# A change to a kernel

A Trainium2 kernel in raw Bass. Each change is traced through the code before it is run; then its result is given, and at the end why.

## The inputs

From the reference program:

~~~python
D_MODEL = 1024
BATCH = 1
SEQ = 4096
DEPTH = 1
CHUNK = 64
MIX_WIDTH = D_MODEL
POOL_WIDTH = MIX_WIDTH // 2
ATTN_WIDTH = MIX_WIDTH - POOL_WIDTH
POOL_WINDOWS = (2, 4, 8, 16)
N_POOL_GROUPS = len(POOL_WINDOWS)
POOL_GROUP_DIM = POOL_WIDTH // N_POOL_GROUPS
HEAD_DIM = 64
N_HEADS = ATTN_WIDTH // HEAD_DIM
LEFT_CHUNKS = 8
BAND = (LEFT_CHUNKS + 1) * CHUNK
MAX_REL = 64
N_REL = 2 * MAX_REL + 1
IN_PROJ_WIDTH = 2 * POOL_WIDTH + 4 * ATTN_WIDTH
EPS = 1e-6
MASK_VALUE = -1e30
kernel_name = "hybrid_pool_chunkattn_block"
_drawn_inputs = setup_inputs
def setup_inputs(seed: int = 0) -> dict:
    key = jax.random.key(seed)
    ks = jax.random.split(key, 9)
    x = jax.random.normal(ks[0], (BATCH, SEQ, D_MODEL), jnp.float32)
    norm_gain = 1.0 + 0.02 * jax.random.normal(ks[1], (DEPTH, D_MODEL), jnp.float32)
    w_in = jax.random.normal(ks[2], (DEPTH, D_MODEL, IN_PROJ_WIDTH), jnp.float32) * D_MODEL ** -0.5
    pool_w = jax.random.normal(ks[3], (DEPTH, N_POOL_GROUPS, POOL_GROUP_DIM, POOL_GROUP_DIM), jnp.float32) * POOL_GROUP_DIM ** -0.5
    pool_scale = 1.0 + 0.02 * jax.random.normal(ks[4], (DEPTH, POOL_WIDTH), jnp.float32)
    rel_bias = 0.5 * jax.random.normal(ks[5], (DEPTH, N_HEADS, N_REL), jnp.float32)
    w_out = jax.random.normal(ks[6], (DEPTH, MIX_WIDTH, D_MODEL), jnp.float32) * MIX_WIDTH ** -0.5
    final_norm_gain = 1.0 + 0.02 * jax.random.normal(ks[7], (D_MODEL,), jnp.float32)
    return {"x": x, "norm_gain": norm_gain, "w_in": w_in, "pool_w": pool_w,
            "pool_scale": pool_scale, "rel_bias": rel_bias, "w_out": w_out,
            "final_norm_gain": final_norm_gain}
def setup_inputs(seed=0):
    import zlib
    import numpy as np
    out = dict(_drawn_inputs(seed))
    spreads = {}
    factors = {'norm_gain': 5.269, 'pool_scale': 8.0, 'rel_bias': 4.543, 'final_norm_gain': 2.862}
    for name, (base, spread) in spreads.items():
        noise = np.random.default_rng([zlib.crc32(name.encode()), seed]).standard_normal(out[name].shape)
        drawn = base * np.exp(spread * noise) if base else spread * noise
        out[name] = __import__('jax').numpy.asarray(drawn.astype(out[name].dtype))
    for name, factor in factors.items():
        out[name] = (out[name] * factor).astype(out[name].dtype)
    return out
~~~

## The kernel

This version passes the check below. Parts that the changes do not touch are left out, as marked.

~~~python
import math
from contextlib import ExitStack
import concourse.bass as bass
from concourse import mybir
F32 = mybir.dt.float32
F16 = mybir.dt.float16
BF16 = mybir.dt.bfloat16
ALU = mybir.AluOpType
ACT = mybir.ActivationFunctionType
P = 128
SEQ, D = 4096, 1024
KT = D // P
POOL, ATTN, DH, HEADS = 512, 512, 64, 8
WINDOWS = (2, 4, 8, 16)
GROUPS = len(WINDOWS)
CHUNK, MAX_REL = 64, 64
N_REL = 2 * MAX_REL + 1
EPS = 1e-6
NEG = -1e30
MASK = 61440.0
WS = 64.0
YS = 1.0 / 16
PS = 16.0
PT = 512
PTILES = SEQ // PT
PBLK = PT // P
HIST = 16
GORDER = (3, 2, 1, 0)
AT = 256
ATILES = SEQ // AT
RING = 6
VRING = 8
NKT = ATTN // P
CHUNKS_LOOPED = 2
GROUP_BLOCKS = (((0, 0, 1), (1, 0, 2), (5, 1, 1)), ((2, 0, 2), (3, 0, 2)), ((4, 0, 2),))
GROUP_AT = (0, 512, 1024)
GROUP_BIAS = ((384, 128, 0), (256, 128, 128), (0, 256, 0))
EXT = 2 * P + 512
def at_least(eng, sem, n):
    if not isinstance(n, int) or n > 0:
        eng.wait_ge(sem, n)
def place(i, j):
    for g, blocks in enumerate(GROUP_BLOCKS):
        c = GROUP_AT[g]
        for bi, j0, n in blocks:
            if bi == i and j0 <= j < j0 + n:
                return c + (j - j0) * P
            c += n * P
    raise ValueError
def build(nc, x, norm_gain, w_in, pool_w, pool_scale, rel_fwd, rel_rev, w_out, final_gain, out):
# ... lines 51 to 54 left out
    h_dram = nc.dram_tensor("h_split", (ATILES, P, 2 * KT * AT), F16, kind="Internal").ap()
    r_dram = nc.dram_tensor("residual", (SEQ // P, P, D), F32, kind="Internal").ap()
    rel_dram = nc.dram_tensor("rel_rows", (2, HEADS, EXT), F32, kind="Internal").ap()
    bq_dram = nc.dram_tensor("bias_by_query", (HEADS, P, 640), F32, kind="Internal").ap()
    bk_dram = nc.dram_tensor("bias_by_key", (HEADS, P, 256), F32, kind="Internal").ap()
    ctx = ExitStack()
    with ctx:
        def sb(stack, name, shape, dt):
            return stack.enter_context(nc.sbuf_tensor(name, shape, dt))
        def sem(name):
            return ctx.enter_context(nc.semaphore(name))
        psum = [ctx.enter_context(nc.psum_tensor(f"bank{i}", [P, 512], F32)) for i in range(6)]
        wide = ctx.enter_context(nc.psum_tensor("bank67", [P, 1024], F32))
# ... lines 68 to 105 left out
        S = {n: sem("p_" + n) for n in names}
# ... lines 107 to 115 left out
        STARTUP = len(chunks)
        def staged(n):
            whole = (wa_h if n < 8 else wa_l)[:, 2 * (n % 8):2 * (n % 8) + 2, :]
            return whole.rearrange("p a n -> p (a n)").bitcast(F32)
        def steps_before(t, k):
            done = sum(3 + g + 1 for g in GORDER[:k])
            total = sum(3 + g + 1 for g in GORDER)
            if isinstance(t, int) and t == 0:
                return done + 2 * k
            return total * t + 2 * GROUPS + done
# ... lines 126 to 128 left out
        def transposed(t, b):
            return op if isinstance(t, int) and t == 1 and b in (1, 3) else tr
        def p_phase_pe(pe):
# ... lines 132 to 168 left out
            def project(t, more=True):
                pe.wait_ge(S["xtl_done"], 2 * PBLK * t + 2 * PBLK)
                for k, g in enumerate(GORDER):
                    for what in range(2):
# ... lines 173 to 182 left out
                        for kt in range(KT):
# ... lines 184 to 187 left out
                            mm = nc.tensor.matmul(bank[:, :], wl, hT[:, 0, kt, :], start=False, stop=(kt == KT - 1))
                        mm.then_inc(S["g_mm" if what else "v_mm"], 1)
            def output(t, ts, b):
                n = PBLK * t + b
                if b == 0:
                    pe.wait_ge(S["yl_done"], GROUPS * t + GROUPS)
                    if ts == 0:
                        pe.wait_ge(S["w_lo"], 2 * GROUPS + NKT)
                for n2 in range(2):
                    if b > 0 or (isinstance(t, int) and t == PTILES - 1):
                        pe.wait_ge(S["r_done"], 2 * n - 1 + n2)
                    for kt in range(NKT):
                        yh = yp_h[:, ts % 2, kt, b * P:(b + 1) * P]
                        yl = yp_l[:, ts % 2, kt, b * P:(b + 1) * P]
                        for part, w in ((yh, wot_h), (yh, wot_l), (yl, wot_h)):
                            mm = nc.tensor.matmul(op[n2], part, w[:, kt, n2 * 512:(n2 + 1) * 512],
                                                  start=(kt == 0 and w is wot_h and part is yh),
                                                  stop=(kt == NKT - 1 and part is yl))
                mm.then_inc(S["op_mm"], 1)
# ... lines 207 to 230 left out
        def p_phase_act(act):
            def copy_transposed(k):
                for half in range(2):
                    act.wait_ge(S["fold_t"], 2 * k + half + 1)
                    at_least(act, S["fold_mm"], 2 * (k - 1))
                    nc.scalar.activation(wvT[:, k % 2, half * 512:(half + 1) * 512], op[half],
                                         ACT.Copy).then_inc(S["fold_copied"], 1)
# ... lines 238 to 251 left out
            def split_hi_looped(t, i):
                act.wait_ge(w_loaded[i], 16 * t + 16)
                nc.scalar.activation(wa_h[:, CHUNKS_LOOPED * t + i, :], wst[:, i, :, :].rearrange("p k n -> p (k n)"),
                                     ACT.Copy, scale=WS).then_inc(S["w_hi"], 1)
            def square(t, b):
                n = PBLK * t + b
                act.wait_ge(x_loaded[b % 2], 16 * (2 * t + b // 2 + 1))
                at_least(act, S["ms_done"], n - 1)
                at_least(act, S["ss_done"], n)
                nc.scalar.activation(junk[:, :], xin[:, b % 2, :], ACT.Square, scale=D ** -0.5,
                                     accum_out=stat[:, b % 2:b % 2 + 1]).then_inc(S["ss_done"], 1)
# ... lines 263 to 284 left out
            def y_hi(t, ts, k):
                m = GROUPS * t + k
                act.wait_ge(S["y_done"], m + 1)
                nc.scalar.activation(yp_h[:, ts % 2, GORDER[k], :], vb[:, k % 2, HIST:],
                                     ACT.Copy).then_inc(S["yh_done"], 1)
            def tile(t, ts, more=True, before=True):
                value(t, 0)
                if more:
# ... lines 293 to 334 left out
        def p_phase_dve(dve):
# ... lines 336 to 351 left out
            def split_lo_looped(t, i):
                c = CHUNKS_LOOPED * t + i
                dve.wait_ge(S["w_hi"], STARTUP + 1 + c)
                nc.vector.scalar_tensor_tensor(
                    out=wa_l[:, c, :], in0=wst[:, i, :, :].rearrange("p k n -> p (k n)"), scalar=WS,
                    in1=wa_h[:, c, :], op0=ALU.mult, op1=ALU.subtract).then_inc(S["w_lo"], 1)
# ... lines 358 to 374 left out
            def pool(t, k):
# ... lines 376 to 380 left out
                def link(ins):
                    ins.then_inc(S["step_done"], 1)
                    step[0] = step[0] + 1
                    return step[0]
# ... lines 385 to 418 left out
                nc.vector.scalar_tensor_tensor(
                    out=v[:, HIST:], in0=other, scalar=psc[:, g:g + 1], in1=sig[:, :],
                    op0=ALU.mult, op1=ALU.mult).then_inc(S["y_done"], 1)
            def residual(t, b):
                n = PBLK * t + b
                dve.wait_ge(S["op_mm"], n + 1)
                dve.wait_ge(xres_loaded[b % 2], 16 * (2 * t + b // 2 + 1))
                for n2 in range(2):
                    cols = slice(n2 * 512, (n2 + 1) * 512)
                    nc.vector.scalar_tensor_tensor(
                        out=xres[:, b % 2, cols], in0=op[n2], scalar=1.0 / (WS * YS), in1=xres[:, b % 2, cols],
                        op0=ALU.mult, op1=ALU.add).then_inc(S["r_done"], 1)
            def tile(t, more=True, before=True):
                pool(t, 0)
                if more:
# ... lines 434 to 484 left out
        def p_phase_pool(pool):
            def rstd(t, b):
                n = PBLK * t + b
                s = b % 2
                pool.wait_ge(S["ss_done"], n + 1)
                at_least(pool, S["xn_done"], n - 1)
                nc.gpsimd.tensor_tensor(stat[:, 2 + s:3 + s], stat[:, s:s + 1], eps[:, :], ALU.add).then_inc(S["ms_done"], 1)
                pool.wait_ge(S["ms_done"], n + 1)
                nc.gpsimd.tensor_tensor(stat[:, 4 + s:5 + s], stat[:, 2 + s:3 + s], pow_half[:, :],
                                        ALU.pow).then_inc(S["rstd_done"], 1)
            def y_lo(t, ts, k):
                m = GROUPS * t + k
                pool.wait_ge(S["yh_done"], m + 1)
                if ts == 0 and k == 0:
                    pool.wait_ge(S["ext_stored"], 16)
                nc.gpsimd.tensor_tensor(yp_l[:, ts % 2, GORDER[k], :], vb[:, k % 2, HIST:],
                                        yp_h[:, ts % 2, GORDER[k], :], ALU.subtract).then_inc(S["yl_done"], 1)
# ... lines 502 to 519 left out
            pool.wait_ge(S["consts"], 2)
            for g, w in enumerate(WINDOWS):
                for c in range(w - 1):
                    nc.gpsimd.memset(inv_count[:, g, c:c + 1], 1.0 / (c + 1))
                ins = nc.gpsimd.memset(inv_count[:, g, w - 1:], 1.0 / w)
            ins.then_inc(S["consts"], 1)
            for b in range(PBLK):
                rstd(0, b)
            tile(0, 0)
            with pool.Fori(0, (PTILES - 2) // 2) as it:
# ... lines 530 to 534 left out
        def p_phase_sp(sp):
# ... lines 536 to 545 left out
            def load_chunk_looped(t, i):
                c = CHUNKS_LOOPED * t + i
                if not (isinstance(t, int) and t == 0):
                    sp.wait_ge(S["w_lo"], STARTUP + c - 1)
                start = (c + 2 * GROUPS) * P
                src = win_v[:, :, bass.ds(start, P)]
                sp.dma_start(wst[:, i, :, :], src).then_inc(w_loaded[i], 16)
            def load_x(t, b):
                n = PBLK * t + b
                at_least(sp, S["xn_done"], n - 1)
                sp.dma_start(xin[:, b % 2, :], x_blk[n]).then_inc(x_loaded[b % 2], 16)
            def load_res(t, b):
                n = PBLK * t + b
                if isinstance(n, int) and n < 2:
                    sp.wait_ge(S["fold_mm"], 2 * GROUPS)
                else:
                    sp.wait_ge(r_stored[b % 2], 16 * (2 * t + b // 2))
                sp.dma_start(xres[:, b % 2, :], x_blk[n]).then_inc(xres_loaded[b % 2], 16)
            def store_res(t, b):
                n = PBLK * t + b
                sp.wait_ge(S["r_done"], 2 * n + 2)
                sp.dma_start(r_dram[n], xres[:, b % 2, :]).then_inc(r_stored[b % 2], 16)
            def store_h(t):
                sp.wait_ge(S["xtl_done"], 2 * PBLK * t + 2 * PBLK)
                for half in range(2):
                    sp.dma_start(h_dram[2 * t + half].rearrange("p (a n) -> p a n", a=2 * KT),
                                 hT[:, :, :, half * AT:(half + 1) * AT].rearrange("p s k n -> p (s k) n")
                                 ).then_inc(S["h_stored"], 16)
            def stores(t, more=True):
                for b in range(PBLK):
                    store_res(t, b)
                    if more or b < 2:
                        load_res(t if b < 2 else t + 1, (b + 2) % PBLK)
            def tile(t, more=True, before=True):
                if more:
                    load_x(t + 1, 0)
# ... lines 582 to 584 left out
                if more:
                    load_x(t + 1, 2)
                    load_x(t + 1, 3)
                if before:
                    stores(t - 1)
                if more:
# ... lines 591 to 611 left out
            sp.wait_ge(S["ext_stored"], 16)
            for r, (dst, width) in enumerate(((bq_dram, 640), (bk_dram, 256))):
                sp.dma_start(dst, bass.AP(rel_dram.tensor, r * HEADS * EXT + P - 1, [[EXT, HEADS], [-1, P], [1, width]])
                             ).then_inc(S["bias_stored"], 16)
            tile(0, before=False)
            with sp.Fori(0, PTILES - 2) as it:
                tile(it + 1)
# ... lines 619 to 654 left out
        names = """inputs_used phase v_ones k_ones mask_rows bias_q_loaded bias_k_loaded mask_done fg_loaded h_loaded
            unit_mm unit_hi unit_done moved_k moved_q
            max_mm max_done m16_done mrow_mm mrow_done st_mm bias_done exp_done ph_done pl_done
            pv_mm rc_done ya_done yt_mm yth_done ytl_done ss_done ms_done rstd_done fin_done""".split()
        A = {n: sem("a_" + n) for n in names}
# ... lines 660 to 665 left out
        KSCALE, QSCALE = 1 / WS, 1 / (WS * math.sqrt(DH))
        YSCALE = YS * 0.5 / WS
        LAST = ATILES - 1
        def ring(t, i):
            return (2 * t - 4 + i) % RING
        def vring(t, i):
            return (2 * t - 4 + i) % VRING
        def first_block(t):
            return max(0, 4 - 2 * t)
        def groups(t):
            found = []
            for g, blocks in enumerate(GROUP_BLOCKS):
                have = [b for b in blocks if b[0] >= first_block(t)]
                if have:
                    found.append((g, have))
            return found
        def seq(t, h, k):
            n = len(groups(t))
            if t == 0:
                return n * h + k
            return HEADS * 3 * t - HEADS + n * h + k
        def span(g, have):
            cols = [(place(i, j0) - GROUP_AT[g], n * P) for i, j0, n in have]
            return cols[0][0], cols[-1][0] + cols[-1][1]
        FIRST = {"q": 0, "v": 4, "g": 6, "k": 8, "o": 12}
        def unit(kind, t, i):
            at = t if kind != "o" else t + 1
            before = 12 * at + 4 * max(0, at - 1)
            if kind == "o" and t == LAST:
                return before + i
            return before + FIRST[kind] + i
        def turned(kind, t, i):
            return 12 * t + FIRST[kind] + i
        def fill(h):
            if h < 4:
                return [("q", h, 0, 10), ("q", h, 10, 24)]
            return [("v", (h - 4) // 2, 12 * (h % 2), 12 * (h % 2) + 5), ("v", (h - 4) // 2, 12 * (h % 2) + 5, 12 * (h % 2) + 12)]
        def a_phase_pe(pe):
            def part(kind, t, i, first, last):
                n = unit(kind, t, i)
                bank = pja[n % 2]
                if first == 0:
                    if kind == "q" and i == 0:
                        pe.wait_ge(A["h_loaded"], 16 * t + 16)
                    if n >= 2:
                        pe.wait_ge(A["unit_done"], n - 1)
                for m in range(first, last):
                    kt, p = m // 3, m % 3
                    if kind in "qk":
                        c = i + (4 if kind == "k" else 0)
                        w = (wa_l if p == 2 else wa_h)[:, c, kt * P:(kt + 1) * P]
                        mm = nc.tensor.matmul(bank[:, 0:AT], w, hT2[:, 1 if p == 1 else 0, kt, :],
                                              start=(m == 0), stop=(m == 23))
                    else:
                        c = 12 if kind == "g" else 8
                        w = (wa_l if p == 1 else wa_h)[:, c:c + 4, kt * P:(kt + 1) * P]
                        mm = nc.tensor.matmul(bank[:, :].rearrange("p (c n) -> p c n", c=4),
                                              hT2[:, 1 if p == 2 else 0, kt, i * P:(i + 1) * P], w,
                                              start=(m == 0), stop=(m == 23))
                if last == 24:
                    mm.then_inc(A["unit_mm"], 1)
            def output(t, i, first=0, last=12):
                j, n2 = i // 2, i % 2
                n = unit("o", t, i)
                bank = pja[n % 2]
                if first == 0:
                    if j == 0:
                        pe.wait_ge(A["ytl_done"], 2 * t + 1)
                    else:
                        pe.wait_ge(A["ytl_done"], 2 * t + 2)
                    pe.wait_ge(A["unit_done"], n - 1)
                for m in range(first, last):
                    kt, p = m // 3, m % 3
                    yh = (yT_l if p == 2 else yT_h)[:, kt, j * P:(j + 1) * P]
                    w = (wob_l if p == 1 else wob_h)[:, kt, n2 * 512:(n2 + 1) * 512]
                    mm = nc.tensor.matmul(bank[:, :], yh, w, start=(m == 0), stop=(m == 11))
                if last == 12:
                    mm.then_inc(A["unit_mm"], 1)
            def maxima(t, h, j):
                if t == 0 and h == 0 and j == 0:
                    pe.wait_ge(A["phase"], 3)
                    pe.wait_ge(A["v_ones"], 1)
                    pe.wait_ge(A["k_ones"], 1)
                if h == 0 and j == 0:
                    pe.wait_ge(A["moved_k"], 96 * t + 96)
                    pe.wait_ge(A["moved_q"], 96 * t + 96)
                    if t > 0:
                        pe.wait_ge(A["ytl_done"], 2 * t)
                n = 2 * HEADS * t + 2 * h + j
                if n > 0:
                    pe.wait_ge(A["max_done"], n)
                c = max(0, first_block(t) - j) * P
                while c < 640:
                    i = j + c // P
                    run = 1
                    while (c + run * P < 640 and (c + run * P) % 512 and ring(t, i + run) == ring(t, i) + run):
                        run += 1
                    r = ring(t, i)
                    mm = nc.tensor.matmul(wide[:, c:c + run * P], qs[:, h, j * P:(j + 1) * P],
                                          ks[:, h, r * P:(r + run) * P], start=True, stop=True)
                    c += run * P
                mm.then_inc(A["max_mm"], 1)
            def max_rows(t, h):
                pe.wait_ge(A["m16_done"], HEADS * t + h + 1)
                if t > 0 or h > 0:
                    pe.wait_ge(A["mrow_done"], HEADS * t + h)
                if h == 0 and t > 0:
                    pe.wait_ge(A["ytl_done"], 2 * t)
                for j in range(2):
                    mm = nc.tensor.matmul(tra[:, j * P:(j + 1) * P], m16[:, h % 2, j:j + 1].to_broadcast([P, P]),
                                          ident16[:, :], start=True, stop=True)
                mm.then_inc(A["mrow_mm"], 1)
            def scores(t, h, k):
                g, have = groups(t)[k]
                n = seq(t, h, k)
                bank = sta[n % 2]
                if n >= 2:
                    pe.wait_ge(A["exp_done"], n - 1)
                if k == 0:
                    pe.wait_ge(A["mrow_done"], HEADS * t + h + 1)
                for i, j0, w in have:
                    r = ring(t, i)
                    c = place(i, j0) - GROUP_AT[g]
                    dst = bank[:, c:c + w * P]
                    qcols = slice(j0 * P, (j0 + w) * P)
                    nc.tensor.matmul(dst, ks[:, h, r * P:(r + 1) * P], qs[:, h, qcols], start=True, stop=False)
                    if i >= 2:
                        mm = nc.tensor.matmul(dst, kl[0:DH + 1, h, r * P:(r + 1) * P], qm[0:DH + 1, h, qcols],
                                              start=False, stop=True)
                        continue
                    for j in range(j0, j0 + w):
                        rows = P if i == j else DH + 1
                        mm = nc.tensor.matmul(bank[:, c + (j - j0) * P:c + (j - j0 + 1) * P],
                                              kl[0:rows, h, r * P:(r + 1) * P],
                                              qm[0:rows, h, j * P:(j + 1) * P], start=False,
                                              stop=(j == j0 + w - 1))
                mm.then_inc(A["st_mm"], 1)
# ... lines 803 to 817 left out
            def branch_transposes(t, j):
                bank = tra if j == 0 else wide
                pe.wait_ge(A["ya_done"], 2 * HEADS * t + 2 * HEADS)
                if j == 1:
                    pe.wait_ge(A["max_done"], 2 * HEADS * (t + 1))
                else:
                    pe.wait_ge(A["mrow_done"], HEADS * (t + 1))
                for q in range(NKT):
                    mm = nc.tensor.transpose(bank[:, q * P:(q + 1) * P], y[:, j, q * P:(q + 1) * P], ident[:, :])
                mm.then_inc(A["yt_mm"], 1)
            def boundary(t):
                part("g", t, 0, 0, 24)
                if t > 0:
                    values(t - 1, HEADS - 1)
                part("g", t, 1, 0, 24)
                if t > 0:
                    for j in range(2):
                        branch_transposes(t - 1, j)
                for i in range(4):
                    part("k", t, i, 0, 24)
                if t == 0:
                    for j in range(2):
                        maxima(t, 0, j)
                    max_rows(t, 0)
                    return
                output(t - 1, 0)
                output(t - 1, 1)
                output(t - 1, 2, 0, 6)
                maxima(t, 0, 0)
                output(t - 1, 2, 6, 12)
                output(t - 1, 3, 0, 5)
                maxima(t, 0, 1)
                output(t - 1, 3, 5, 12)
                max_rows(t, 0)
            def heads(t):
                for h in range(HEADS):
                    last = len(groups(t)) - 1
                    fillers = [(kind, t + 1, i, a, b) for kind, i, a, b in fill(h)] if t < LAST else []
                    for k in range(last):
                        scores(t, h, k)
                        if h + 1 < HEADS:
                            maxima(t, h + 1, k)
                        if fillers:
                            part(*fillers.pop(0))
                    if last == 1:
                        if h + 1 < HEADS:
                            maxima(t, h + 1, 1)
                        if fillers:
                            part(*fillers.pop(0))
                    scores(t, h, last)
                    if h + 1 < HEADS:
                        max_rows(t, h + 1)
                    if h > 0:
                        values(t, h - 1)
            pe.wait_ge(A["inputs_used"], 5)
            for i in range(4):
                part("q", 0, i, 0, 24)
            for i in range(2):
                part("v", 0, i, 0, 24)
            for t in range(ATILES):
                boundary(t)
                heads(t)
            values(LAST, HEADS - 1)
            for j in range(2):
                branch_transposes(LAST, j)
            for i in range(4):
                output(LAST, i)
        def a_phase_act(act):
            def unit_hi(kind, t, i):
                n = unit(kind, t, i)
                act.wait_ge(A["unit_mm"], n + 1)
                bank = pja[n % 2]
                if kind in "qk":
                    which = 1 if kind == "q" else 0
                    if i == 0 and t > 0:
                        act.wait_ge(A["moved_q" if which else "moved_k"], 96 * t)
                    ins = nc.scalar.activation(nat[:, which, 0, i, :], bank[:, 0:AT], ACT.Copy,
                                               scale=QSCALE if which else KSCALE)
                elif kind == "v":
                    r = vring(t, 4 + i)
                    ins = nc.scalar.activation(v_h[:, r, :, 0:DH], bank[:, :].rearrange("p (h d) -> p h d", h=HEADS),
                                               ACT.Copy, scale=1 / WS)
                else:
                    if i == 1:
                        act.wait_ge(A["unit_done"], unit("g", t, 0) + 1)
                    elif t > 1:
                        act.wait_ge(A["ss_done"], 2 * (t - 1))
                    ins = nc.scalar.activation(sig2[:, :], bank[:, :], ACT.Tanh, scale=0.5 / WS)
                ins.then_inc(A["unit_hi"], 1)
            def branch_hi(t, j):
                bank = tra if j == 0 else wide
                act.wait_ge(A["yt_mm"], 2 * t + j + 1)
                nc.scalar.activation(yT_h[:, :, j * P:(j + 1) * P],
                                     bank[:, 0:512].rearrange("p (k n) -> p k n", k=NKT),
                                     ACT.Copy, scale=YSCALE).then_inc(A["yth_done"], 1)
            def max_row(t, h):
                if t == 0 and h == 0:
                    act.wait_ge(A["mask_rows"], 5)
                act.wait_ge(A["mrow_mm"], HEADS * t + h + 1)
                nc.scalar.activation(qm[DH:DH + 1, h, :], tra[DH:DH + 1, 0:AT], ACT.Copy).then_inc(A["mrow_done"], 1)
            def exponential(t, h, k):
                g, have = groups(t)[k]
                n = seq(t, h, k)
                s = n % 2
                a, b = span(g, have)
                act.wait_ge(A["bias_done"], n + 1)
                if n >= 2:
                    act.wait_ge(A["pl_done"], n - 1)
                nc.scalar.activation(p32[:, s, a:b], sta[s][:, a:b], ACT.Exp).then_inc(A["exp_done"], 1)
                act.wait_ge(A["exp_done"], n + 1)
                if k == 0 and not (t == 0 and h < 2):
                    act.wait_ge(A["pv_mm"], HEADS * t + h - 1)
                c = GROUP_AT[g]
                nc.scalar.activation(p_h[:, h % 2, c + a:c + b], p32[:, s, a:b], ACT.Copy).then_inc(A["ph_done"], 1)
            def square(t, j):
                n = 2 * t + j
                act.wait_ge(A["unit_done"], unit("o", t, 2 * j + 1) + 1)
                if n > 0:
                    act.wait_ge(A["ss_done"], n)
                if t > 0:
                    act.wait_ge(A["ms_done"], n - 1)
                nc.scalar.activation(sig2[:, :].bitcast(BF16), res[:, j, :], ACT.Square, scale=D ** -0.5,
                                     accum_out=stat[:, 8 + j:9 + j]).then_inc(A["ss_done"], 1)
            def boundary(t):
                unit_hi("g", t, 0)
                unit_hi("g", t, 1)
                if t > 0:
                    for j in range(2):
                        branch_hi(t - 1, j)
                for i in range(4):
                    unit_hi("k", t, i)
                max_row(t, 0)
            def heads(t):
                for h in range(HEADS):
                    last = len(groups(t)) - 1
                    for k in range(last):
                        exponential(t, h, k)
                    if t < LAST:
                        for kind, i, a, b in fill(h):
                            if b == 24:
                                unit_hi(kind, t + 1, i)
                    if h + 1 < HEADS:
                        max_row(t, h + 1)
                    exponential(t, h, last)
                    if t > 0 and h < 2:
                        square(t - 1, h)
            act.wait_ge(A["inputs_used"], 5)
            for i in range(4):
                unit_hi("q", 0, i)
            for i in range(2):
                unit_hi("v", 0, i)
            for t in range(ATILES):
                boundary(t)
                heads(t)
            for j in range(2):
                branch_hi(LAST, j)
            for j in range(2):
                square(LAST, j)
        def a_phase_dve(dve):
            def unit_lo(kind, t, i):
                n = unit(kind, t, i)
                dve.wait_ge(A["unit_hi"], turned(kind, t, i) + 1)
                bank = pja[n % 2]
                if kind in "qk":
                    which = 1 if kind == "q" else 0
                    ins = nc.vector.scalar_tensor_tensor(
                        out=nat[:, which, 1, i, :], in0=bank[:, 0:AT], scalar=QSCALE if which else KSCALE,
                        in1=nat[:, which, 0, i, :], op0=ALU.mult, op1=ALU.subtract)
                elif kind == "v":
                    r = vring(t, 4 + i)
                    ins = nc.vector.scalar_tensor_tensor(
                        out=v_l[:, r, :, :], in0=bank[:, :].rearrange("p (h d) -> p h d", h=HEADS), scalar=1 / WS,
                        in1=v_h[:, r, :, 0:DH], op0=ALU.mult, op1=ALU.subtract)
                else:
                    if t > 0:
                        dve.wait_ge(A["ya_done"], 2 * HEADS * t)
                    ins = nc.vector.scalar_tensor_tensor(
                        out=gate[:, i, :], in0=sig2[:, :], scalar=1.0, in1=bank[:, :],
                        op0=ALU.add, op1=ALU.mult)
                ins.then_inc(A["unit_done"], 1)
            def branch_lo(t, j):
                bank = tra if j == 0 else wide
                dve.wait_ge(A["yth_done"], 2 * t + j + 1)
                nc.vector.scalar_tensor_tensor(
                    out=yT_l[:, :, j * P:(j + 1) * P], in0=bank[:, 0:512].rearrange("p (k n) -> p k n", k=NKT),
                    scalar=YSCALE, in1=yT_h[:, :, j * P:(j + 1) * P],
                    op0=ALU.mult, op1=ALU.subtract).then_inc(A["ytl_done"], 1)
            def mask_bias():
                dve.wait_ge(A["bias_q_loaded"], 16)
                dve.wait_ge(A["bias_k_loaded"], 16)
                dve.wait_ge(A["fg_loaded"], 16)
                nc.vector.memset(bias_q[CHUNK:P, :, 0:CHUNK], NEG).then_inc(A["mask_done"], 1)
                nc.vector.memset(bias_q[0:CHUNK, :, 640 - CHUNK:640], NEG).then_inc(A["mask_done"], 1)
                nc.vector.memset(bias_k[CHUNK:P, :, 0:CHUNK], NEG).then_inc(A["mask_done"], 1)
                dve.wait_ge(A["mask_done"], 3)
            def maximum(t, h, j):
                n = 2 * HEADS * t + 2 * h + j
                c = max(0, first_block(t) - j) * P
                dve.wait_ge(A["max_mm"], n + 1)
                if n > 0:
                    dve.wait_ge(A["max_done"], n)
                if j == 0 and not (t == 0 and h < 2):
                    dve.wait_ge(A["m16_done"], HEADS * t + h - 1)
                nc.vector.tensor_tensor_reduce(
                    junk2[:, c:640], wide[:, c:640], bias_q[:, h, c:640], 1.0, -3e38, ALU.add, ALU.max,
                    mx[:, h % 2, j:j + 1]).then_inc(A["max_done"], 1)
            def minus_max(t, h):
                dve.wait_ge(A["max_done"], 2 * (HEADS * t + h + 1))
                if not (t == 0 and h < 2):
                    dve.wait_ge(A["mrow_mm"], HEADS * t + h - 1)
                nc.vector.tensor_scalar(m16[:, h % 2, :], mx[:, h % 2, :], -1.0, math.log(PS),
                                        ALU.mult, ALU.add).then_inc(A["m16_done"], 1)
            def add_bias(t, h, k):
                g, have = groups(t)[k]
                n = seq(t, h, k)
                bank = sta[n % 2]
                c, w, b = GROUP_BIAS[g]
                dve.wait_ge(A["st_mm"], n + 1)
                nc.vector.tensor_tensor(bank[:, c:c + w], bank[:, c:c + w], bias_k[:, h, b:b + w],
                                        ALU.add).then_inc(A["bias_done"], 1)
            def attend(t, h):
                n = HEADS * t + h
                acc = pva[:, 0:2 * (DH + 1)].rearrange("p (j d) -> p j d", j=2)
                dve.wait_ge(A["pv_mm"], n + 1)
                if n >= 2:
                    dve.wait_ge(A["ya_done"], 2 * (n - 1))
                nc.vector.reciprocal(rc[:, h % 2, :], acc[:, :, DH]).then_inc(A["rc_done"], 1)
                dve.wait_ge(A["rc_done"], n + 1)
                if h == 0 and t > 0:
                    dve.wait_ge(A["yt_mm"], 2 * t)
                for j in range(2):
                    nc.vector.scalar_tensor_tensor(
                        out=y[:, j, h * DH:(h + 1) * DH], in0=acc[:, j, 0:DH], scalar=rc[:, h % 2, j:j + 1],
                        in1=gate[:, j, h * DH:(h + 1) * DH], op0=ALU.mult, op1=ALU.mult).then_inc(A["ya_done"], 1)
            def residual(t, i):
                j, n2 = i // 2, i % 2
                n = unit("o", t, i)
                dve.wait_ge(A["unit_mm"], n + 1)
                dve.wait_ge(res_loaded[j], 16 * t + 16)
                cols = slice(n2 * 512, (n2 + 1) * 512)
                nc.vector.scalar_tensor_tensor(
                    out=res[:, j, cols], in0=pja[n % 2][:, :], scalar=1.0 / (WS * YS), in1=res[:, j, cols],
                    op0=ALU.mult, op1=ALU.add).then_inc(A["unit_done"], 1)
            def finish(t, j):
                n = 2 * t + j
                dve.wait_ge(A["rstd_done"], n + 1)
                nc.vector.scalar_tensor_tensor(
                    out=res[:, j, :], in0=res[:, j, :], scalar=stat[:, 12 + j:13 + j], in1=fgain[:, :],
                    op0=ALU.mult, op1=ALU.mult).then_inc(A["fin_done"], 1)
            def boundary(t):
                if t > 0:
                    attend(t - 1, HEADS - 1)
                unit_lo("g", t, 0)
                unit_lo("g", t, 1)
                if t > 0:
                    for j in range(2):
                        branch_lo(t - 1, j)
                for i in range(4):
                    unit_lo("k", t, i)
                if t == 0:
                    mask_bias()
                    for j in range(2):
                        maximum(t, 0, j)
                    minus_max(t, 0)
                    return
                residual(t - 1, 0)
                residual(t - 1, 1)
                maximum(t, 0, 0)
                residual(t - 1, 2)
                maximum(t, 0, 1)
                minus_max(t, 0)
                residual(t - 1, 3)
            def heads(t):
                for h in range(HEADS):
                    last = len(groups(t)) - 1
                    for k in range(last):
                        add_bias(t, h, k)
                        if h + 1 < HEADS:
                            maximum(t, h + 1, k)
                    if h + 1 < HEADS:
                        if last == 1:
                            maximum(t, h + 1, 1)
                        minus_max(t, h + 1)
                    if t < LAST:
                        for kind, i, a, b in fill(h):
                            if b == 24:
                                unit_lo(kind, t + 1, i)
                    add_bias(t, h, last)
                    if h > 0:
                        attend(t, h - 1)
                    if t > 0 and h in (2, 3):
                        finish(t - 1, h - 2)
            dve.wait_ge(A["inputs_used"], 5)
            nc.vector.memset(v_h[:, :, :, DH:DH + 1], 1.0).then_inc(A["v_ones"], 1)
            for i in range(4):
                unit_lo("q", 0, i)
            for i in range(2):
                unit_lo("v", 0, i)
            for t in range(ATILES):
                boundary(t)
                heads(t)
            attend(LAST, HEADS - 1)
            for j in range(2):
                branch_lo(LAST, j)
            for i in range(4):
                residual(LAST, i)
            for j in range(2):
                finish(LAST, j)
        def a_phase_pool(pool):
            def p_lo(t, h):
                for k, (g, have) in enumerate(groups(t)):
                    n = seq(t, h, k)
                    s = n % 2
                    a, b = span(g, have)
                    c = GROUP_AT[g]
                    pool.wait_ge(A["ph_done"], n + 1)
                    nc.gpsimd.tensor_tensor(p_l[:, h % 2, c + a:c + b], p32[:, s, a:b], p_h[:, h % 2, c + a:c + b],
                                            ALU.subtract).then_inc(A["pl_done"], 1)
            def rstd(t, j):
                n = 2 * t + j
                pool.wait_ge(A["ss_done"], n + 1)
                if t > 0:
                    pool.wait_ge(A["fin_done"], n - 1)
                nc.gpsimd.tensor_tensor(stat[:, 10 + j:11 + j], stat[:, 8 + j:9 + j], eps[:, :], ALU.add).then_inc(A["ms_done"], 1)
                pool.wait_ge(A["ms_done"], n + 1)
                nc.gpsimd.tensor_tensor(stat[:, 12 + j:13 + j], stat[:, 10 + j:11 + j], pow_half[:, :],
                                        ALU.pow).then_inc(A["rstd_done"], 1)
# ... lines 1145 to 1149 left out
            nc.gpsimd.memset(q_rows[:, :, 0, :], 0.0).then_inc(A["mask_rows"], 1)
            nc.gpsimd.memset(q_rows[:, :, 1, :], MASK).then_inc(A["mask_rows"], 1)
            pool.wait_ge(A["mask_rows"], 4)
            nc.gpsimd.memset(kl[DH:DH + 1, :, :], 1.0).then_inc(A["k_ones"], 1)
            pool.nop().then_inc(A["mask_rows"], 1)
            pool.dma_start(bias_q[:, :, :], bq_dram.rearrange("h p c -> p h c")).then_inc(A["bias_q_loaded"], 16)
            for t in range(ATILES):
                for h in range(HEADS):
                    p_lo(t, h)
                    if t > 0 and h in (1, 2):
                        rstd(t - 1, h - 1)
            for j in range(2):
                rstd(LAST, j)
        def a_phase_sp(sp):
            def load_h(t):
                sp.dma_start(hT2[:, :, :, :].rearrange("p s k n -> p (s k n)"), h_dram[t]).then_inc(A["h_loaded"], 16)
            def load_residual(t, j):
                if t > 0:
                    sp.wait_ge(out_stored[j], 16 * t)
                sp.dma_start(res[:, j, :], r_dram[2 * t + j]).then_inc(res_loaded[j], 16)
            def store(t, j):
                sp.wait_ge(A["fin_done"], 2 * t + j + 1)
                sp.dma_start(out_blk[2 * t + j], res[:, j, :]).then_inc(out_stored[j], 16)
            def move(dst, src, name):
                sp.dma_start(dst, src).then_inc(A[name], 16)
            def move_q(t):
                sp.wait_ge(A["unit_done"], unit("q", t, 3) + 1)
                if t > 0:
                    sp.wait_ge(A["st_mm"], seq(t - 1, HEADS, 0))
                for o in range(2):
                    half = slice(o * DH, (o + 1) * DH)
                    move(qs[0:DH, o::2, :], nat[half, 1, 0, :, :], "moved_q")
                    move(qs[DH:P, o::2, :], nat[half, 1, 1, :, :], "moved_q")
                    move(qm[0:DH, o::2, :], nat[half, 1, 0, :, :], "moved_q")
            def move_k(t):
                r = ring(t, 4) * P
                new = slice(r, r + AT)
                sp.wait_ge(A["unit_done"], unit("k", t, 3) + 1)
                for o in range(2):
                    half = slice(o * DH, (o + 1) * DH)
                    for p0 in (0, DH):
                        move(ks[p0:p0 + DH, o::2, new], nat[half, 0, 0, :, :], "moved_k")
                    move(kl[0:DH, o::2, new], nat[half, 0, 1, :, :], "moved_k")
            sp.wait_ge(A["phase"], 3)
            sp.dma_start(bias_k[:, :, :], bk_dram.rearrange("h p c -> p h c")).then_inc(A["bias_k_loaded"], 16)
            sp.dma_start(fgain[:, :], final_gain.rearrange("(a d) -> a d", a=1).to_broadcast([P, D])).then_inc(A["fg_loaded"], 16)
            for t in range(ATILES):
                move_q(t)
                move_k(t)
                if t < LAST:
                    sp.wait_ge(A["unit_mm"], unit("k", t, 3) + 1)
                    load_h(t + 1)
                if t > 0:
                    for j in range(2):
                        store(t - 1, j)
                for j in range(2):
                    load_residual(t, j)
            for j in range(2):
                store(LAST, j)
            for j in range(2):
                sp.wait_ge(out_stored[j], 16 * ATILES)
        block = ctx.enter_context(nc.Block())
        @block.tensor
        def _(pe):
            p_phase_pe(pe)
            a_phase_pe(pe)
        @block.scalar
        def _(act):
            p_phase_act(act)
            a_phase_act(act)
        @block.vector
        def _(dve):
            p_phase_dve(dve)
            a_phase_dve(dve)
        @block.gpsimd
        def _(pool):
            p_phase_pool(pool)
            a_phase_pool(pool)
        @block.sync
        def _(sp):
            p_phase_sp(sp)
            a_phase_sp(sp)
def kernel(x, norm_gain, w_in, pool_w, pool_scale, rel_bias, w_out, final_norm_gain):
# ... lines 1233 to 1242 left out
    args = [nc.dram_tensor(k, v.shape, mybir.dt.from_np(v.dtype), kind="ExternalInput").ap() for k, v in arrays.items()]
    args.append(nc.dram_tensor("out", (1, SEQ, D), F32, kind="ExternalOutput").ap())
    build(nc, *args)
    r = run_bass_kernel_spmd(nc, [arrays], core_ids=[0])
    return r.results[0]["out"]
~~~

## The check

Each version is built for the chip and then run in the instruction-level simulator with its race detector on. The run must end, and the outputs must be finite and agree with the reference within bounds. A version can fail by a data race, a semaphore race, a deadlock, NaN or inf, wrong values, a read of memory that it has not written, or a refusal by the build. The simulator fills memory that was never written with NaN and refuses most reads of bytes that still belong to an earlier tile.

## Change 1, to the kernel above

~~~diff
--- before.py
+++ after.py
@@ -687,19 +687,24 @@
         def span(g, have):
             cols = [(place(i, j0) - GROUP_AT[g], n * P) for i, j0, n in have]
             return cols[0][0], cols[-1][0] + cols[-1][1]
-        FIRST = {"q": 0, "v": 4, "g": 6, "k": 8, "o": 12}
+        ORDER = [("q", 0, i) for i in range(4)]
+        for at in range(ATILES):
+            ORDER += [("g", at, i) for i in range(2)] + [("k", at, i) for i in range(4)] + [("v", at, i) for i in range(2)]
+            if at < LAST:
+                ORDER += [("q", at + 1, i) for i in range(4)]
+            if at > 0:
+                ORDER += [("o", at - 1, i) for i in range(4)]
+        ORDER += [("o", LAST, i) for i in range(4)]
+        UNIT = {what: n for n, what in enumerate(ORDER)}
+        TURNED = {what: n for n, what in enumerate(w for w in ORDER if w[0] != "o")}
         def unit(kind, t, i):
-            at = t if kind != "o" else t + 1
-            before = 12 * at + 4 * max(0, at - 1)
-            if kind == "o" and t == LAST:
-                return before + i
-            return before + FIRST[kind] + i
+            return UNIT[kind, t, i]
         def turned(kind, t, i):
-            return 12 * t + FIRST[kind] + i
-        def fill(h):
+            return TURNED[kind, t, i]
+        def fill(t, h):
             if h < 4:
-                return [("q", h, 0, 10), ("q", h, 10, 24)]
-            return [("v", (h - 4) // 2, 12 * (h % 2), 12 * (h % 2) + 5), ("v", (h - 4) // 2, 12 * (h % 2) + 5, 12 * (h % 2) + 12)]
+                return [("q", t + 1, h, 0, 10), ("q", t + 1, h, 10, 24)] if t < LAST else []
+            return [("o", t - 1, h - 4, 0, 5), ("o", t - 1, h - 4, 5, 12)] if t > 0 else []
         def a_phase_pe(pe):
             def part(kind, t, i, first, last):
                 n = unit(kind, t, i)
@@ -825,6 +830,11 @@
                 for q in range(NKT):
                     mm = nc.tensor.transpose(bank[:, q * P:(q + 1) * P], y[:, j, q * P:(q + 1) * P], ident[:, :])
                 mm.then_inc(A["yt_mm"], 1)
+            def filler(kind, t, i, first, last):
+                if kind == "o":
+                    output(t, i, first, last)
+                else:
+                    part(kind, t, i, first, last)
             def boundary(t):
                 part("g", t, 0, 0, 24)
                 if t > 0:
@@ -835,35 +845,27 @@
                         branch_transposes(t - 1, j)
                 for i in range(4):
                     part("k", t, i, 0, 24)
-                if t == 0:
-                    for j in range(2):
-                        maxima(t, 0, j)
-                    max_rows(t, 0)
-                    return
-                output(t - 1, 0)
-                output(t - 1, 1)
-                output(t - 1, 2, 0, 6)
+                part("v", t, 0, 0, 24)
                 maxima(t, 0, 0)
-                output(t - 1, 2, 6, 12)
-                output(t - 1, 3, 0, 5)
+                part("v", t, 1, 0, 10)
                 maxima(t, 0, 1)
-                output(t - 1, 3, 5, 12)
+                part("v", t, 1, 10, 24)
                 max_rows(t, 0)
             def heads(t):
                 for h in range(HEADS):
                     last = len(groups(t)) - 1
-                    fillers = [(kind, t + 1, i, a, b) for kind, i, a, b in fill(h)] if t < LAST else []
+                    fillers = fill(t, h)
                     for k in range(last):
                         scores(t, h, k)
                         if h + 1 < HEADS:
                             maxima(t, h + 1, k)
                         if fillers:
-                            part(*fillers.pop(0))
+                            filler(*fillers.pop(0))
                     if last == 1:
                         if h + 1 < HEADS:
                             maxima(t, h + 1, 1)
                         if fillers:
-                            part(*fillers.pop(0))
+                            filler(*fillers.pop(0))
                     scores(t, h, last)
                     if h + 1 < HEADS:
                         max_rows(t, h + 1)
@@ -872,8 +874,6 @@
             pe.wait_ge(A["inputs_used"], 5)
             for i in range(4):
                 part("q", 0, i, 0, 24)
-            for i in range(2):
-                part("v", 0, i, 0, 24)
             for t in range(ATILES):
                 boundary(t)
                 heads(t)
@@ -939,6 +939,8 @@
                 nc.scalar.activation(sig2[:, :].bitcast(BF16), res[:, j, :], ACT.Square, scale=D ** -0.5,
                                      accum_out=stat[:, 8 + j:9 + j]).then_inc(A["ss_done"], 1)
             def boundary(t):
+                if t > 1:
+                    square(t - 2, 1)
                 unit_hi("g", t, 0)
                 unit_hi("g", t, 1)
                 if t > 0:
@@ -946,29 +948,28 @@
                         branch_hi(t - 1, j)
                 for i in range(4):
                     unit_hi("k", t, i)
+                for i in range(2):
+                    unit_hi("v", t, i)
                 max_row(t, 0)
             def heads(t):
                 for h in range(HEADS):
                     last = len(groups(t)) - 1
                     for k in range(last):
                         exponential(t, h, k)
-                    if t < LAST:
-                        for kind, i, a, b in fill(h):
-                            if b == 24:
-                                unit_hi(kind, t + 1, i)
+                    if t < LAST and h < 4:
+                        unit_hi("q", t + 1, h)
                     if h + 1 < HEADS:
                         max_row(t, h + 1)
                     exponential(t, h, last)
-                    if t > 0 and h < 2:
-                        square(t - 1, h)
+                    if t > 0 and h == 6:
+                        square(t - 1, 0)
             act.wait_ge(A["inputs_used"], 5)
             for i in range(4):
                 unit_hi("q", 0, i)
-            for i in range(2):
-                unit_hi("v", 0, i)
             for t in range(ATILES):
                 boundary(t)
                 heads(t)
+            square(LAST - 1, 1)
             for j in range(2):
                 branch_hi(LAST, j)
             for j in range(2):
@@ -1074,19 +1075,16 @@
                         branch_lo(t - 1, j)
                 for i in range(4):
                     unit_lo("k", t, i)
+                if t > 1:
+                    for j in range(2):
+                        finish(t - 2, j)
+                unit_lo("v", t, 0)
                 if t == 0:
                     mask_bias()
-                    for j in range(2):
-                        maximum(t, 0, j)
-                    minus_max(t, 0)
-                    return
-                residual(t - 1, 0)
-                residual(t - 1, 1)
-                maximum(t, 0, 0)
-                residual(t - 1, 2)
-                maximum(t, 0, 1)
+                for j in range(2):
+                    maximum(t, 0, j)
                 minus_max(t, 0)
-                residual(t - 1, 3)
+                unit_lo("v", t, 1)
             def heads(t):
                 for h in range(HEADS):
                     last = len(groups(t)) - 1
@@ -1098,27 +1096,25 @@
                         if last == 1:
                             maximum(t, h + 1, 1)
                         minus_max(t, h + 1)
-                    if t < LAST:
-                        for kind, i, a, b in fill(h):
-                            if b == 24:
-                                unit_lo(kind, t + 1, i)
+                    if t < LAST and h < 4:
+                        unit_lo("q", t + 1, h)
+                    if t > 0 and h >= 4:
+                        residual(t - 1, h - 4)
                     add_bias(t, h, last)
                     if h > 0:
                         attend(t, h - 1)
-                    if t > 0 and h in (2, 3):
-                        finish(t - 1, h - 2)
             dve.wait_ge(A["inputs_used"], 5)
             nc.vector.memset(v_h[:, :, :, DH:DH + 1], 1.0).then_inc(A["v_ones"], 1)
             for i in range(4):
                 unit_lo("q", 0, i)
-            for i in range(2):
-                unit_lo("v", 0, i)
             for t in range(ATILES):
                 boundary(t)
                 heads(t)
             attend(LAST, HEADS - 1)
             for j in range(2):
                 branch_lo(LAST, j)
+            for j in range(2):
+                finish(LAST - 1, j)
             for i in range(4):
                 residual(LAST, i)
             for j in range(2):
@@ -1156,8 +1152,10 @@
             for t in range(ATILES):
                 for h in range(HEADS):
                     p_lo(t, h)
-                    if t > 0 and h in (1, 2):
-                        rstd(t - 1, h - 1)
+                    if t > 0 and h == 6:
+                        rstd(t - 1, 0)
+                if t > 0:
+                    rstd(t - 1, 1)
             for j in range(2):
                 rstd(LAST, j)
         def a_phase_sp(sp):
@@ -1196,14 +1194,19 @@
             for t in range(ATILES):
                 move_q(t)
                 move_k(t)
-                if t < LAST:
-                    sp.wait_ge(A["unit_mm"], unit("k", t, 3) + 1)
-                    load_h(t + 1)
+                if t > 1:
+                    for j in range(2):
+                        store(t - 2, j)
                 if t > 0:
                     for j in range(2):
-                        store(t - 1, j)
-                for j in range(2):
-                    load_residual(t, j)
+                        load_residual(t - 1, j)
+                if t < LAST:
+                    sp.wait_ge(A["unit_mm"], unit("v", t, 1) + 1)
+                    load_h(t + 1)
+            for j in range(2):
+                store(LAST - 1, j)
+            for j in range(2):
+                load_residual(LAST, j)
             for j in range(2):
                 store(LAST, j)
             for j in range(2):
~~~

### Trace

1. Hunks in order.
- `FIRST` goes. `ORDER` lists units as q(0), then per tile g×2, k×4, v×2, q(t+1)×4, o(t-1)×4, then o(LAST). `UNIT` and `TURNED` index it. `fill(t, h)` gives q for h<4 and o(t-1) for h≥4. This touches banks `pja[n % 2]` and semaphores `unit_mm`, `unit_hi`, `unit_done`.
- PE: `filler` is added; v(t) moves into `boundary(t)` around `maxima`, and the outputs move into `heads`; the initial v parts go.
- ACT: `square(t-1,0)` moves to h==6 and `square(t-2,1)` to the head of `boundary(t)`; `unit_hi("v")` moves to the boundary. This touches `sig2` and `stat`.
- DVE: `finish(t-2)` and v go into the boundary, `residual(t-1)` into heads 4 to 7.
- Pool: `rstd(t-1,0)` at h==6, `rstd(t-1,1)` after the head loop.
- SP: `store(t-2)`, `load_residual(t-1)`, and `load_h(t+1)` after v(t,1).

2. Unit numbers against the three engines.
- PE at t=0 issues q(0) as 0-3, g as 4-5, k as 6-9, v as 10-11, then q(1) as 12-15. At t=1: g 16-17, k 18-21, v 22-23, q(2) 24-27, o(0) 28-31. That is `ORDER`. At t=15 there is no q, o(14) follows v(15), and o(15) is last.
- DVE increments `unit_done` in the same order: g, k, v0, v1, q, residual. The maxima between v0 and v1 use another semaphore.
- ACT turns q, g, k, v, q(t+1), with no o, which is `TURNED`. The counts agree.

3. Are both fillers consumed at each tile? At t=0, `first_block` is 4, so groups 0 and 2 remain and last=1: one pop in the k loop, one under `if last == 1`. From t=1 there are three groups, so last=2 gives two pops. `fill(0, h≥4)` and `fill(15, h<4)` are empty. Every unit reaches `last == 24` or `last == 12`, so `unit_mm` is complete.

4. PSUM banks: both `part` and `output` wait `unit_done >= n - 1`, so unit n-2 in that bank has been read by DVE, which itself waited for ACT on the turned kinds. For o(0,0), n=28, the wait is 27, covering unit 26 in bank 0. v(t,1) is split at 10 around `maxima(t, 0, 1)`, which writes `wide`, so its accumulation group in `pja` is undisturbed.

5. Can the boundary lock? PE: k3, v0, maxima 0, part of v1, maxima 1, rest of v1, `max_rows`. maxima 1 waits `max_done` from maximum 0; on DVE that follows `finish(t-2)` and `unit_lo("v", t, 0)`, neither needing v1. `minus_max` needs both maxima, then `unit_lo("v", t, 1)` needs ACT's v1, which precedes `max_row` on ACT. PE's `max_rows` waits `m16_done`, already issued ahead of v1-lo. At t=0 `moved_q` and `moved_k` need only units 0 to 9. No cycle.

6. Normalisation chain at a middle tile, t=5.
- DVE residual(4,3) runs in heads(5), h=7. ACT `square(4,0)` at h==6 waits unit o(4,1), finished at h=5.
- ACT `square(4,1)` opens boundary(6) and waits o(4,3). Pool `rstd(4,1)` ends its t=5 pass. DVE `finish(4,0)` and `finish(4,1)` run in boundary(6), waiting `rstd_done` 9 and 10.
- `rstd(4,0)` waits `fin_done >= 7`, which finish(3,0) in boundary(5) meets; `rstd(4,1)` waits 8.
- p_lo(5,7) precedes `rstd(4,1)`, so ACT can leave heads(5). The ring stays open.

7. `sig2`: `unit_hi("g", 6, 0)` waits `ss_done >= 10`; square(4,1) is n=9, the tenth increment, issued just above. Its own wait `ss_done >= 9` is met by square(4,0). Had square(4,1) been left after g this would stall, but it is ahead. Square's overwrite of DVE's g operand is excluded by its larger `unit_done` count.

8. `stat`: `square` waits `ms_done >= n - 1`, so Pool has read column 8+j of the previous tile. `rstd` waits `fin_done >= n - 1`, so column 12+j has been read. Both counts hold with the later placement.

9. SP at t=5: move_q(5), move_k(5), store(3), load_residual(4), then load_h(6).
- store(3,j) waits `fin_done` 7 or 8, from boundary(5).
- load_residual(4,j) waits `out_stored[j] >= 64`: stores 0 to 3 are four increments. residual(4) waits `res_loaded >= 80`, the fifth load.
- load_h(6) waits unit v(5,1), the final reader of h(5). PE q(6,0) waits `h_loaded >= 112`. v(5) now reads h(5), guarded by q(5,0)'s earlier wait.
- First trip, t=1: load_residual(0) has no wait and no earlier use in this phase.

10. Removed orderings on v. Formerly v(t) was computed a tile early, and g and k waits covered it. `values` is left out, so its own waits are unseen. For t<15, values(t,0) comes after q(t+1,1), whose `unit_done >= n - 1` includes v(t,1). For t=15 there is no q; values(15,0) to values(15,2) precede the first o.

11. Can values(15,0) read v(15,1) early? Its probabilities depend on `ph_done`, behind `bias_done` of `add_bias(15, 0, 0)`. DVE issues that after `unit_lo("v", 15, 1)`, which waited for ACT's v_h write. The Trainium skill's PSUM page states that the VectorE queue is strict FIFO, and its VectorE page that the next op starts after the pipe drains. That same page warns that the drain is not a visibility fence for a directly following read. Here the reader is PE, several semaphore hops later. The passing code already has such a pattern: many `inv_count` memsets with only the final `ins.then_inc(S["consts"], 1)`. PE issues `scores` only after `mrow_done`, too, which adds time. The suspicion weakens but rests on this completion rule.

12. v ring: v(t) writes slots 2t and 2t+1 mod 8. values(t-1,7), still running in boundary(t), reads blocks 2t-6 to 2t-1, residues 2t+2 to 2t+7. Disjoint. The earlier owner 2t-8 was last used at tile t-2. The ones column is set by `v_ones`, outside 0:DH.

13. `yT_h` and `yT_l` now stay live through heads(t). branch_hi(t) follows `unit_hi("g", t+1, 0)`, whose `unit_mm` count includes all four o(t-1); branch_lo follows `yth_done`. `output` waits `ytl_done` as before. `res`: square(t-1,1) reads before finish, which reads before store, which precedes the next load.

14. Tail. DVE: attend(15,7), branch_lo(15), finish(14), residual(15). ACT runs square(14,1) before branch_hi(15); Pool runs rstd(14,1) at the end of t=15. SP store(14) waits `fin_done` 30, load_residual(15) waits `out_stored >= 240`, which is 15 stores. rstd(15,0) waits `fin_done >= 29`. The last `out_stored` wait of 256 matches sixteen stores.

15. Names and legality: `FIRST` has no remaining printed user; `fill` callers all pass `(t, h)`. The tile and index in `UNIT` keys are Python integers because tiles unroll. Shapes, operands and buffers are unchanged.

16. Weighing: no cycle, unguarded overwrite or miscount was found. The riskiest access is the read of v(15,1) by values(15,0), closed by DVE queue order ahead of `add_bias(15, 0, 0)` and the `bias_done` chain, with the hidden waits of `values` unknown. The forecast is a pass, with a small chance of a race there.

Verdict before the run: it passes the check (chance of passing: 85 in 100).

### Result

The version passed the check. It also gave the right result on a Trainium2 chip.

## Why change 1 passed

A near version deadlocked:

~~~text
DeadlockException: Deadlock detected!
simulate(): machine quiescent with 53 timeline(s) still parked — deadlock:
  core 0 I-15754: parked on SemWait { wait: SyncWait { sync_type: semaphore, id: 169, ant_name: Some("a_unit_mm"), wait_mode: sem_ge_imm, wait_value: Some(40), wait_reg: None }, receive_overhead_ns: 8 }
  core 0 I-19308: parked on SemWait { wait: SyncWait { sync_type: semaphore, id: 192, ant_name: Some("a_rstd_done"), wait_mode: sem_ge_imm, wait_value: Some(2), wait_reg: None }, receive_overhead_ns: 7 }
[cut]
~~~

From that version to this one:

~~~diff
--- before.py
+++ after.py
@@ -1155,7 +1155,6 @@
                     if t > 0 and h == 6:
                         rstd(t - 1, 0)
-                    if t > 1 and h == 0:
-                        rstd(t - 2, 1)
-            rstd(LAST - 1, 1)
+                if t > 0:
+                    rstd(t - 1, 1)
             for j in range(2):
                 rstd(LAST, j)
~~~

The easiest place to break is the `rstd` chain. DVE's `finish(t - 2, j)` now sits in `boundary(t)`, ahead of `maximum(t, 0, j)` and `heads(t)`, so Pool must supply `rstd(t - 2, 1)` before any head of tile t. This version does: `rstd(t - 2, 1)` follows tile t-1's head loop on Pool, and ACT's `square(t - 2, 1)` opens `boundary(t)` ahead of the g units.

The near version ran it at `h == 0` of tile t, after `p_lo(t, 0)`. For t=2, DVE's `finish(0, 1)` waits `rstd_done` >= 2, the printed wait. Pool is behind `p_lo(2, 0)`, which waits `ph_done`; that needs `exponential(2, 0, 0)`, `bias_done` and `add_bias(2, 0, 0)`, which DVE issues only after `finish(0, 1)`. That is a closed cycle.

The other printed wait, `unit_mm` >= 40, is for unit 39, v(2,1). PE holds it half done because `maxima(2, 0, 1)` waits `max_done` >= 33, which DVE cannot reach. Its waiter is ACT's `unit_hi("v", 2, 1)`. SP's wait before `load_h(3)` also uses 40, but SP is held earlier, at `store(0, 1)`, which waits `fin_done` >= 2.

The rule comes from the code: engine queues run in order, and a wait at the head blocks what follows. The chip run also gave the right result.

The trace in hindsight. The forecast was right. Step 6 decided it: it placed `rstd(4,1)` at the end of Pool's t=5 pass, ahead of `finish(4,1)` in boundary(6), which is the order the near version lacked. Step 14 carried the same chain through the tail. Steps 11 and 16 left the read of v(15,1) partly to a completion rule, to added time and to the left-out body of `values`. Head 0's `mrow_done` there gives no order for `unit_lo("v", 15, 1)`, because `minus_max(15, 0)` precedes it; the queue order ahead of `add_bias(15, 0, 0)` and the `bias_done` chain carry it. The race detector raised nothing on that access, which settles the doubt for the check; it does not prove an order on the chip.

To carry over. When a consumer such as `finish` moves ahead of a tile's head loop, check that every producer in its chain is issued before its engine first waits on that loop, here Pool's `rstd` before `p_lo` of the same tile.
